# A change to a kernel

A Trainium2 kernel in Tile. Each change is traced through the code before it is run; then its result is given, and at the end why.

## The inputs

From the reference program:

~~~python
D_MODEL = 1024
BATCH = 1
SEQ = 1024
DEPTH = 1
DEC_BATCH = 8
DEC_SEQ = 16
PAST_LEN = 512
CHUNK = 64
EPS = 1e-6
A_CHUNK = 128
A_GROUPS = 8
A_WIDTH = D_MODEL
A_GDIM = A_WIDTH // A_GROUPS
B_HEADS = 4
B_DK = 256
B_DV = 512
B_QK = B_HEADS * B_DK
B_V = B_HEADS * B_DV
ROPE_BASE = 10000.0
SPLITS = (A_WIDTH, 2 * A_WIDTH, 2 * A_WIDTH + B_QK, 2 * A_WIDTH + 2 * B_QK,
          2 * A_WIDTH + 2 * B_QK + B_V, 2 * A_WIDTH + 2 * B_QK + 2 * B_V)
IN_COLS = 2 * A_WIDTH + 2 * B_QK + 2 * B_V + 2 * D_MODEL
P_HEADS = 8
P_NKEYS = 128
P_EXPERTS = P_NKEYS * P_NKEYS
P_DKEY = 256
P_HALF = P_DKEY // 2
P_TOPK = 16
P_BLOCK = 256
kernel_name = "hybrid_sgu_retention_peer_stream_step"
_drawn_inputs = setup_inputs
def setup_inputs(seed: int = 0) -> dict:
    key = jax.random.key(seed)
    ks = jax.random.split(key, 21)
    f = jnp.float32
    nrm = lambda k, shape, scale: jax.random.normal(k, shape, f) * scale
    return {
        "x_prompt": nrm(ks[0], (BATCH, SEQ, D_MODEL), 1.0),
        "x_sample": nrm(ks[1], (DEC_BATCH, DEC_SEQ, D_MODEL), 1.0),
        "state_ret": nrm(ks[2], (DEPTH, DEC_BATCH, B_HEADS, B_DK, B_DV), 0.1),
        "w_in": nrm(ks[3], (DEPTH, D_MODEL, IN_COLS), D_MODEL ** -0.5),
        "w_s": nrm(ks[4], (DEPTH, A_GROUPS, A_CHUNK, A_CHUNK), A_CHUNK ** -0.5),
        "b_s": 1.0 + nrm(ks[5], (DEPTH, A_GROUPS, A_CHUNK), 0.02),
        "g_sgu": 1.0 + nrm(ks[6], (DEPTH, A_WIDTH), 0.02),
        "w_proj_a": nrm(ks[7], (DEPTH, A_WIDTH, D_MODEL), A_WIDTH ** -0.5),
        "w_proj_b": nrm(ks[8], (DEPTH, B_V, D_MODEL), B_V ** -0.5),
        "b_gate": nrm(ks[9], (DEPTH, 2 * D_MODEL), 0.01),
        "w_out": nrm(ks[10], (DEPTH, D_MODEL, D_MODEL), D_MODEL ** -0.5),
        "g_mix": 1.0 + nrm(ks[11], (DEPTH, D_MODEL), 0.02),
        "g_ffn": 1.0 + nrm(ks[12], (DEPTH, D_MODEL), 0.02),
        "w_query": nrm(ks[13], (DEPTH, D_MODEL, P_HEADS * P_DKEY), D_MODEL ** -0.5),
        "sub_keys_1": nrm(ks[14], (DEPTH, P_NKEYS, P_HALF), P_HALF ** -0.5),
        "sub_keys_2": nrm(ks[15], (DEPTH, P_NKEYS, P_HALF), P_HALF ** -0.5),
        "expert_u": nrm(ks[16], (DEPTH, P_EXPERTS, D_MODEL), D_MODEL ** -0.5),
        "expert_v": nrm(ks[17], (DEPTH, P_EXPERTS, D_MODEL), D_MODEL ** -0.5),
        "g_final": 1.0 + nrm(ks[18], (D_MODEL,), 0.02),
    }
def setup_inputs(seed=0):
    import zlib
    import numpy as np
    out = dict(_drawn_inputs(seed))
    spreads = {}
    factors = {'b_s': 8.0,
     'g_sgu': 2.759,
     'b_gate': 8.0,
     'g_ffn': 8.0,
     'w_query': 4.169,
     'sub_keys_1': 4.204,
     'sub_keys_2': 4.248,
     'expert_u': 4.605,
     'expert_v': 4.128,
     'g_final': 2.899}
    for name, (base, spread) in spreads.items():
        noise = np.random.default_rng([zlib.crc32(name.encode()), seed]).standard_normal(out[name].shape)
        drawn = base * np.exp(spread * noise) if base else spread * noise
        out[name] = __import__('jax').numpy.asarray(drawn.astype(out[name].dtype))
    for name, factor in factors.items():
        out[name] = (out[name] * factor).astype(out[name].dtype)
    return out
~~~

## The kernel

This version passes the check below. Parts that the changes do not touch are left out, as marked.

~~~python
from contextlib import ExitStack
import concourse.bass as bass
import concourse.tile as tile
from concourse import mybir
from concourse._compat import with_exitstack
F32 = mybir.dt.float32
F32R = mybir.dt.float32r
BF16 = mybir.dt.bfloat16
I32 = mybir.dt.int32
U32 = mybir.dt.uint32
AF = mybir.ActivationFunctionType
OP = mybir.AluOpType
AX = mybir.AxisListType
P = 128
D = 1024
KD = D // P
NTILE = 9
HEADS, DK, DV = 4, 256, 512
PH, NKEYS, TOPK = 8, 128, 16
HK = PH * TOPK
NB, LS = 8, 16
PAST = 512
EPS = 1e-6
GAMMA = [1.0 - 2.0 ** (-5.0 - h) for h in range(HEADS)]
U_IN, U_PA, U_PB, U_OUT, U_Q, N_UNITS = 0, 80, 88, 104, 112, 128
C_GMIX, C_GSGU, C_BG, C_SK1, C_SK2 = 0, 8, 16, 32, 160
N_VEC = 288
K_KDP, K_EPP, K_DMP, K_TRI, K_IOTA, K_ID = 0, 4, 8, 520, 648, 776
N_CST = 904
S_KDS, S_EPS, S_DMS, S_TRS = 0, 32, 36, 548
N_SMP = 676
GROUPS = [[0], [1, 2, 3, 4], [5, 6, 7, 8]]
JOBS = [("g", 0), ("p", 1), ("g", 2), ("p", 3), ("g", 4), ("p", 7), ("p", 8), ("g", 5), ("g", 6)]
DENSE = [t for kind, t in JOBS if kind == "p"]
TD = len(DENSE) * P
LT = 16
BE = 4
@with_exitstack
def step_kernel(ctx: ExitStack, tc: tile.TileContext, x, state, wall, wst, bs, rows, vec, cst, smp, cosd, sind, euv,
                eud, evd,
                y_p, y_s, st_p, st_s, sgu_s):
    nc = tc.nc
    ctx.enter_context(tc.manual_schedule())
    const = ctx.enter_context(tc.tile_pool(name="const", bufs=1))
    dr = ctx.enter_context(tc.tile_pool(name="dr", bufs=1, space=bass.MemoryType.DRAM))
    peer = ctx.enter_context(tc.tile_pool(name="peer", bufs=1))
    wp = ctx.enter_context(tc.tile_pool(name="wp", bufs=2))
    trunk_sb, trunk_ps = ExitStack(), ExitStack()
    act = trunk_sb.enter_context(tc.tile_pool(name="act", bufs=1))
    gp = trunk_ps.enter_context(tc.tile_pool(name="gp", bufs=2, space=bass.MemoryType.PSUM))
    sp = trunk_ps.enter_context(tc.tile_pool(name="sp", bufs=4, space=bass.MemoryType.PSUM))
    mm, tr = nc.tensor.matmul, nc.tensor.transpose
    cs = const.tile([P, N_CST], F32, name="cs")
    nc.sync.dma_start(cs, cst)
    vc = const.tile([P, N_VEC], F32, name="vc")
    nc.sync.dma_start(vc, vec)
    ident = cs[:, K_ID:K_ID + P]
    sk = [vc[:, C_SK1:C_SK1 + P], vc[:, C_SK2:C_SK2 + P]]
    hb = const.tile([P, 16], F32, name="hb")
    nc.vector.tensor_scalar(hb, vc[:, C_BG:C_BG + 16], 0.5, None, op0=OP.mult)
    epst = const.tile([P, 1], F32, name="epst")
    nc.vector.memset(epst, EPS)
    gfin = const.tile([P, D], F32, name="gfin")
    nc.sync.dma_start(gfin, row_bcast(rows, 2))
    xsp, tsp, ssp = [], [], []
    for i in range(NTILE):
        xsp.append(dr.tile([P, D], F32, name=f"xsp{i}"))
        tsp.append(dr.tile([P, D], F32, name=f"tsp{i}"))
        ssp.append(dr.tile([P, PH, 2 * P], F32, name=f"ssp{i}"))
    pdr = dr.tile([TD // LT, P, NKEYS * LT], F32, name="pdr")
    iota = const.tile([P, TOPK], BF16, name="iota")
    nc.vector.tensor_copy(iota, cs[:, K_IOTA:K_IOTA + TOPK])
    stsp = [dr.tile([P, 2, DV], F32, name=f"stsp{h}") for h in range(HEADS)]
    order = []
    for g in range(len(GROUPS)):
        for h in range(HEADS):
            for b in (8 + h, 12 + h, 16 + 2 * h, 17 + 2 * h, 24 + 2 * h, 25 + 2 * h):
                order += [U_IN + 2 * b, U_IN + 2 * b + 1]
# ... lines 79 to 86 left out
        order += [U_OUT + i for i in range(8)] + [U_Q + i for i in range(16)]
    per = len(order) // len(GROUPS)
    whole = lambda n: len(GROUPS[n // per]) == 1
    NRAW, NPART, NBK = 2, 3, 3
    wst_ = {"take": 0, "load": 0, "split": 0}
    raws, parts = {}, {}
    def load(n):
        u, whole_tag = order[n], ("wraw", "whi", "wlo")[n % 3]
        t = wp.tile([P, 4, 256], F32, name="wraw", **({"tag": whole_tag} if whole(n) else {}),
                    bufs=NPART if whole(n) and n % 3 else NRAW)
        nc.sync.dma_start(t, wall[u])
        return t
    def take():
        n = wst_["take"]
        wst_["take"] += 1
        while wst_["split"] < min(n + 2, len(order)):
# ... lines 103 to 110 left out
            else:
                hi = wp.tile([P, 4, 256], F32R, name="whi", bufs=NPART)
                lo = wp.tile([P, 4, 256], F32R, name="wlo", bufs=NPART)
# ... lines 114 to 118 left out
    def products(w, a):
        return [(w[0], a[0])] if len(a) == 1 else [(w[0], a[0]), (w[1], a[0]), (w[0], a[1])]
    late = []
    def store(out, src, after=2):
        late.append([after, out, src])
    def flush(all_=False):
        for e in late:
            e[0] -= 1
        while late and (all_ or late[0][0] <= 0):
            _, out, src = late.pop(0)
            nc.sync.dma_start(out, src)
    def mm_us(n, parts=3):
        return n / 2400.0 * (4 if parts == 1 else 1)
    def gemm_f(acts, T, base, nk=2):
        ps = gp.tile([P, 2, 512], F32, name="gps")
# ... lines 134 to 144 left out
    def gemm_t(acts, nt, base):
        ps = gp.tile([P, 4, 256], F32, name="gps")
# ... lines 147 to 157 left out
        return ps[:, :nt]
    def split(parts, src, scale=None):
        if scale is None:
            nc.scalar.copy(parts[0], src)
        else:
            nc.scalar.activation(parts[0], src, AF.Copy, scale=scale)
        if len(parts) == 1:
            return
        if scale is None:
            nc.vector.tensor_tensor(parts[1], src, parts[0].bitcast(F32), op=OP.subtract)
        else:
            nc.vector.scalar_tensor_tensor(parts[1], src, scale, parts[0].bitcast(F32), op0=OP.mult, op1=OP.subtract)
    def sumsq(src, dst):
        junk = gp.tile([P, D], F32, name="gps")
        nc.scalar.activation(junk, src, AF.Square, accum_out=dst)
    def rstd_of(r, ssq, n, bias):
        nc.scalar.activation(r, ssq, AF.Sqrt, scale=1.0 / n, bias=bias)
        nc.vector.reciprocal(r, r)
    def pair_tiles(pool, T, tag, k=KD):
        return [pool.tile([P, k, T], F32R if T > P else F32, name=f"{tag}{j}", tag=f"{tag}{j}")
                for j in range(2 if T > P else 1)]
    def trunk(gi):
        tl = GROUPS[gi]
        nt = len(tl)
        T = nt * P
        sample = tl[0] == 0
        hT = pair_tiles(act, T, "h")
        with tc.tile_pool(name="p0", bufs=1) as pl:
            xt = pl.tile([P, nt, D], F32, name="xt")
            ss = pl.tile([P, 4], F32, name="ss")
# ... lines 188 to 193 left out
            for k in range(KD):
                ps = sp.tile([P, 512], F32, name="sps")
# ... lines 196 to 199 left out
        with tc.tile_pool(name="pm", bufs=1) as pm:
            pb = pm.tile([P, KD, T], F32, name="pb")
            with tc.tile_pool(name="p1", bufs=1) as pl:
                yield from retention(pl, tl, nt, T, sample, hT, pb)
            with tc.tile_pool(name="p2", bufs=1) as pl:
# ... lines 205 to 208 left out
        with tc.tile_pool(name="p3", bufs=1) as py:
            tT = pair_tiles(py, T, "y")
            with tc.tile_pool(name="p4", bufs=1) as pl:
                yield from project(pl, tl, nt, T, mT, tT)
                flush(True)
            with tc.tile_pool(name="p5", bufs=1) as pl:
                yield from query(pl, tl, nt, T, tT)
                flush(True)
    def retention(pl, tl, nt, T, sample, hT, pb):
        cosT = pl.tile([P, T], F32, name="cosT")
        sinT = pl.tile([P, T], F32, name="sinT")
        nc.sync.dma_start(cosT, cosd[:, tl[0] * P:tl[0] * P + T])
        nc.sync.dma_start(sinT, sind[:, tl[0] * P:tl[0] * P + T])
        cos2 = cosT[:, None, :].to_broadcast([P, 2, T])
        sin2 = sinT[:, None, :].to_broadcast([P, 2, T])
        if sample:
            cm = pl.tile([P, S_TRS], F32, name="cm")
            nc.sync.dma_start(cm, smp[:, :S_TRS])
            qm = pl.tile([P, 2, NB, 2 * LS], F32, name="qm")
            nc.vector.memset(qm, 0.0)
        def rotary(ps, name):
            a = pl.tile([P, 2, T], F32, name=name)
            b = pl.tile([P, 2, T], F32, name="rot", tag="sg")
            nc.vector.tensor_tensor(a, ps, cos2, op=OP.mult)
            nc.vector.tensor_tensor(b, ps, sin2, op=OP.mult)
            nc.vector.tensor_tensor(a[:, 0], a[:, 0], b[:, 1], op=OP.subtract)
            nc.vector.tensor_tensor(a[:, 1], a[:, 1], b[:, 0], op=OP.add)
            return a
        def finish(o):
            ybT = pair_tiles(pl, T, "y", 4)
            for i in range(nt):
                ps = sp.tile([P, 4, P], F32, name="sps")
                for k in range(4):
                    tr(ps[:, k], o[:, i, k * P:(k + 1) * P], ident)
                split([t[:, :, i * P:(i + 1) * P] for t in ybT], ps)
            return ybT
        def merge_b(ybT, h):
            for cb in range(4):
                dst = pb[:, 2 * cb:2 * cb + 2]
                if h == HEADS - 1:
                    th = pl.tile([P, 2, T], F32, name="th", tag="sg")
# ... lines 250 to 261 left out
        for h in range(HEADS):
# ... lines 263 to 267 left out
            v = pl.tile([P, nt, DV], F32, name="v")
# ... lines 269 to 271 left out
            sc = pl.tile([P, nt, P], F32, name="sc")
            kt = pl.tile([P, nt, 256], F32, name="kt")
            for i, t in enumerate(tl):
                cols = slice(i * P, (i + 1) * P)
                ps = sp.tile([P, 512], F32, name="sps")
# ... lines 277 to 282 left out
                if t == 0:
                    nc.scalar.copy(kt[:, i], ps[:, P:3 * P])
                    for c in range(2):
                        qv = q[:, c, cols].rearrange("p (b a l) -> p b a l", a=2, l=LS)
                        dv = qm[:, c].rearrange("p (b a) m -> p b a m", a=2)
                        for a in range(2):
                            nc.vector.tensor_copy(dv[:, :, a, a * LS:(a + 1) * LS], qv[:, :, a])
                else:
                    nc.scalar.activation(kt[:, i], ps[:, P:3 * P], AF.Copy, scale=cs[:, K_KDP + h:K_KDP + h + 1])
                yield 0.6
            ss = pl.tile([P, 4], F32, name="ss", bufs=2)
            S = None
            if tl[0] > 1:
                S = pl.tile([P, 2, DV], F32, name="S")
                nc.sync.dma_start(S, stsp[h])
            for i, t in enumerate(tl):
                cols = slice(i * P, (i + 1) * P)
                po = sp.tile([P, DV], F32, name="sps")
                if t == 0:
                    mm(po, sc[:, i], v[:, i], start=True, stop=False)
                    for b in range(NB):
                        c0 = S_KDS + h * NB + b
                        for c in range(2):
                            Sb = pl.tile([P, DV], F32, name="Sb", bufs=6)
                            nc.sync.dma_start(Sb, state[b, h, c * P:(c + 1) * P])
                            kb = pl.tile([P, P], F32, name="kb", bufs=2)
                            nc.scalar.activation(kb, kt[:, i, c * P:(c + 1) * P], AF.Copy, scale=cm[:, c0:c0 + 1])
                            pu = sp.tile([P, DV], F32, name="sps")
                            mm(pu, kb, v[:, i], start=True, stop=True)
                            r = 2 * LS * (b // 2)
                            mm(po[r:r + 2 * LS], qm[:, c, b], Sb, start=False, stop=b % 2 == 1 and c == 1)
                            nc.vector.scalar_tensor_tensor(Sb, Sb, GAMMA[h] ** LS, pu, op0=OP.mult, op1=OP.add)
                            store(st_s[b, h, c * P:(c + 1) * P], Sb, 1)
                        yield 3.5
                else:
                    mm(po, sc[:, i], v[:, i], start=True, stop=S is None)
                    pus = []
                    for c in range(2):
                        pu = sp.tile([P, DV], F32, name="sps")
                        mm(pu, kt[:, i, c * P:(c + 1) * P], v[:, i], start=True, stop=True)
                        pus.append(pu)
                    if S is not None:
                        for c in range(2):
                            mm(po, q[:, c, cols], S[:, c], start=False, stop=c == 1)
                        for c in range(2):
                            nc.vector.scalar_tensor_tensor(S[:, c], S[:, c], GAMMA[h] ** P, pus[c],
                                                           op0=OP.mult, op1=OP.add)
                    else:
                        S = pl.tile([P, 2, DV], F32, name="S")
# ... lines 332 to 340 left out
            rr = pl.tile([P, 4], F32, name="rr", bufs=2)
            ep, e = (cm, S_EPS + h) if sample else (cs, K_EPP + h)
            rstd_of(rr[:, :nt], ss[:, :nt], DV, ep[:, e:e + 1])
            for j in range(2):
                ps = yield from gemm_t(hT, nt, U_IN + 2 * (24 + 2 * h + j))
                sg = pl.tile([P, nt, 256], F32, name="sg", tag="sg")
# ... lines 347 to 354 left out
    def gating(pl, tl, nt, T, sample, hT, pb):
        va = pl.tile([P, nt, D], F32, name="va")
        wsb = {}
        if sample:
            trs = pl.tile([P, P], F32, name="trs")
            nc.sync.dma_start(trs, smp[:, S_TRS:S_TRS + P])
            w16 = pl.tile([P, 8, LS], F32, name="w16")
            for n in range(NB):
                nc.sync.dma_start(w16[n * LS:(n + 1) * LS], wst[:, :LS, :LS].rearrange("g m n -> m g n"))
        def prefetch_ws(g):
            if g < 8:
                bsb = pl.tile([P, P], F32, name="bsb", bufs=2)
                nc.sync.dma_start(bsb, row_bcast(bs, slice(g, g + 1)))
                ws = pl.tile([P, P], F32, name="ws", bufs=2)
                if sample:
                    r16 = lambda a: a.rearrange("p (b l) -> p b l", l=LS)
                    nc.vector.tensor_tensor(r16(ws), r16(trs), w16[:, g, None, :].to_broadcast([P, NB, LS]), op=OP.mult)
                else:
                    nc.sync.dma_start(ws, wst[g])
                    nc.vector.tensor_tensor(ws, ws, cs[:, K_TRI:K_TRI + P], op=OP.mult)
                wsb[g] = ws, bsb
# ... lines 376 to 380 left out
        ss = pl.tile([P, 4], F32, name="ss")
# ... lines 382 to 385 left out
        if sample:
            for j in range(2):
                cols = slice(j * 512, (j + 1) * 512)
                grow = pl.tile([P, 512], F32, name="grow", bufs=2)
# ... lines 390 to 393 left out
        for b in range(4):
            ups = yield from gemm_f(hT, T, U_IN + 2 * b)
            for c in range(2):
                g = 2 * b + c
                uT = pl.tile([P, T], F32, name="uT", bufs=2)
# ... lines 399 to 401 left out
                ps = sp.tile([P, 512], F32, name="sps")
                for i, t in enumerate(tl):
                    mm(ps[:, i * P:(i + 1) * P], va[:, i, g * P:(g + 1) * P], ws, start=True, stop=True)
                yt = pl.tile([P, T], F32, name="yt")
# ... lines 406 to 413 left out
        for cb in range(4):
            ps = yield from gemm_f(hT, T, U_IN + 2 * (32 + cb))
            th = []
            for c in range(2):
                j = 2 * cb + c
                th.append(pl.tile([P, T], F32, name="th", tag="uT", bufs=2))
# ... lines 420 to 425 left out
    def project(pl, tl, nt, T, mT, tT):
        grow = pl.tile([P, D], F32, name="grow")
        nc.sync.dma_start(grow, row_bcast(rows, 1))
        x1 = pl.tile([P, nt, D], F32, name="x1")
# ... lines 430 to 435 left out
        ss = pl.tile([P, 4], F32, name="ss")
        for i, t in enumerate(tl):
            sumsq(x1[:, i], ss[:, i:i + 1])
            rstd_of(ss[:, i:i + 1], ss[:, i:i + 1], D, epst)
            tt = pl.tile([P, D], F32, name="tt", bufs=2)
            nc.vector.scalar_tensor_tensor(tt, x1[:, i], ss[:, i:i + 1], grow, op0=OP.mult, op1=OP.mult)
            store(xsp[t], x1[:, i])
            store(tsp[t], tt, 1)
            for j in range(2):
                ps = sp.tile([P, 4, P], F32, name="sps")
# ... lines 446 to 449 left out
    def query(pl, tl, nt, T, tT):
        def scores(h, qh):
            for i, t in enumerate(tl):
                ps = sp.tile([P, 2, P], F32, name="sps")
                for c in range(2):
                    mm(ps[:, c], qh[:, c, i * P:(i + 1) * P], sk[c], start=True, stop=True)
                st = pl.tile([P, 2, P], F32, name="st", bufs=2 * nt)
                nc.scalar.copy(st, ps)
                store(ssp[t][:, h], st.rearrange("p a b -> p (a b)"), 1)
        prev = None
        for h in range(PH):
            qh = pl.tile([P, 2, T], F32, name="qh", bufs=2)
            nc.scalar.copy(qh, (yield from gemm_f(tT, T, U_Q + 2 * h)))
            if prev:
                scores(*prev)
# ... lines 465 to 468 left out
    GB, AHEAD, LAG = 4, 2, 1
    PACE = [4.2]
    ready = set()
    T_ = {}
    def topk_units(kind, t):
        d = T_[t] = {}
        if kind == "g":
            d["x"] = peer.tile([P, D], F32, name="tx", bufs=2)
            nc.sync.dma_start(d["x"], tsp[t])
            d["acc"] = peer.tile([P, D], F32, name="acc", bufs=2)
            nc.sync.dma_start(d["acc"], xsp[t])
            d["idx"] = peer.tile([P, HK], I32, name="idx", bufs=2)
            d["s"] = peer.tile([P, HK], F32, name="sdot", bufs=2)
        d["w"] = peer.tile([P, HK], F32, name="w", bufs=2)
        v12 = peer.tile([P, 2, PH, TOPK], F32, name="v12")
        i12 = peer.tile([P, 2, PH, TOPK], BF16, name="i12")
        tmp = peer.tile([P, P], F32, name="ktmp")
        sc = {}
        def load_s(h):
            if h < PH:
                sc[h] = peer.tile([P, 2 * P], F32, name="s12", bufs=2)
                nc.sync.dma_start(sc[h], ssp[t][:, h])
        def top16(src, tmp, v, ix):
            nc.vector.max(v[:, :8], src)
            nc.vector.max_index(ix[:, :8], v[:, :8], src)
            nc.vector.match_replace(tmp, v[:, :8], src, -3.0e38)
            nc.vector.max(v[:, 8:], tmp)
            nc.vector.max_index(ix[:, 8:], v[:, 8:], tmp)
        load_s(0)
        load_s(1)
        for h in range(PH):
            iu = peer.tile([P, 2, TOPK], U32, name="iu")
            for c in range(2):
                top16(sc[h][:, c * P:(c + 1) * P], tmp, v12[:, c, h], iu[:, c])
            nc.vector.tensor_copy(i12[:, :, h], iu)
            load_s(h + 2)
            yield 2.5
        cand = peer.tile([P, PH, 64], F32, name="cand", tag="oh")
        lo = 0
        for i0, i1, nj in ((0, 1, 16), (1, 4, 8), (4, 8, 4), (8, 16, 1)):
            ni = i1 - i0
            nc.vector.tensor_tensor(cand[:, :, lo:lo + ni * nj].rearrange("p h (i j) -> p h i j", j=nj),
                                    v12[:, 0, :, i0:i1, None].to_broadcast([P, PH, ni, nj]),
                                    v12[:, 1, :, None, :nj].to_broadcast([P, PH, ni, nj]), op=OP.add)
            lo += ni * nj
        vals = peer.tile([P, PH, TOPK], F32, name="vals")
        pos = peer.tile([P, PH, TOPK], U32, name="pos")
        for h in range(PH):
            top16(cand[:, h], tmp[:, :64], vals[:, h], pos[:, h])
# ... lines 518 to 521 left out
        pf, fi = (peer.tile([P, HK], F32, name=n) for n in ("pf", "fi"))
        sh = peer.tile([P, HK], U32, name="sh")
        ij = peer.tile([P, 2, HK], BF16, name="ij")
        ts, stt, tt = nc.vector.tensor_scalar, nc.vector.scalar_tensor_tensor, nc.vector.tensor_tensor
        nc.vector.tensor_copy(pf, pos)
        ts(sh, pos, 3, None, op0=OP.logical_shift_right)
        ts(fi, sh, -1.0, 0.0, op0=OP.add, op1=OP.max)
        ts(sh, pos, 2, None, op0=OP.logical_shift_right)
        stt(fi, sh, -6.0, fi, op0=OP.add, op1=OP.max)
        stt(fi, pf, -48.0, fi, op0=OP.add, op1=OP.max)
        nc.vector.tensor_copy(ij[:, 0], fi)
        tt(pf, pf, fi, op=OP.subtract)
        m = peer.tile([P, HK], F32, name="m", tag="sh")
        for lim, mul, out in ((8.0, 3.0, pf), (4.0, 4.0, pf), (1.0, 8.0, ij[:, 1])):
            ts(m, fi, lim, mul, op0=OP.min, op1=OP.mult)
            tt(out, pf, m, op=OP.subtract)
        yield 2.0
        e = d["e"] = peer.tile([P, 2, HK], F32, name="e12")
        for c in range(2):
            for q in range(2):
                n, hh = HK // 2, PH // 2
                hs = slice(q * n, (q + 1) * n)
                oh = peer.tile([P, n, TOPK], BF16, name="oh")
# ... lines 545 to 550 left out
        if kind == "g":
            stt(m, e[:, 0], float(NKEYS), e[:, 1], op0=OP.mult, op1=OP.add)
            nc.vector.tensor_copy(d["idx"], m)
        w3 = d["w"].rearrange("p (h k) -> p h k", k=TOPK)
        sm = peer.tile([P, PH], F32, name="sm")
        tt(w3, vals, vals[:, :, 0:1].to_broadcast([P, PH, TOPK]), op=OP.subtract)
        nc.scalar.activation(d["w"], d["w"], AF.Exp)
        nc.vector.tensor_reduce(sm, w3, axis=AX.X, op=OP.add)
        nc.vector.reciprocal(sm, sm)
        tt(w3, w3, sm[:, :, None].to_broadcast([P, PH, TOPK]), op=OP.mult)
        yield 1.0
    queue = []
    def dots(t, j, b):
        d = T_[t]
        nc.vector.tensor_tensor_reduce(out=b[:, :D], in0=b[:, :D], in1=d["x"], op0=OP.mult, op1=OP.add,
                                       scale=1.0, scalar=0.0, accum_out=d["s"][:, j:j + 1])
        nc.scalar.activation(d["s"][:, j:j + 1], d["s"][:, j:j + 1], AF.Gelu_apprx_tanh)
        nc.scalar.activation(d["s"][:, j:j + 1], d["s"][:, j:j + 1], AF.Copy, scale=d["w"][:, j:j + 1])
    def gathered(n_left):
        if len(queue) > AHEAD and queue[AHEAD] is not None:
            dots(*queue[AHEAD])
        if len(queue) > AHEAD + LAG:
            last = queue.pop()
            if last is not None:
                t, j, b = last
                d = T_[t]
                nc.vector.scalar_tensor_tensor(d["acc"], b[:, D:], d["s"][:, j:j + 1], d["acc"], op0=OP.mult, op1=OP.add)
                if j == HK - 1:
                    out_norm(d["acc"], d["x"], t)
                    del T_[t]
    def gather(t):
        d = T_[t]
        for j in range(HK):
            b = peer.tile([P, 2 * D], F32, name="gat", bufs=GB)
            nc.gpsimd.indirect_dma_start(out=b, out_offset=None, in_=euv,
                                         in_offset=bass.IndirectOffsetOnAxis(ap=d["idx"][:, j:j + 1], axis=0))
            queue.insert(0, (t, j, b))
            gathered(1)
            yield PACE[0]
    def drain():
        for _ in range(AHEAD + LAG + 1):
            queue.insert(0, None)
            gathered(0)
        queue.clear()
    def expand(t):
        d = T_.pop(t)
        ps = sp.tile([P, 3, P], F32, name="sps")
        tr(ps[:, 0], d["e"][:, 0], ident)
        tr(ps[:, 1], d["e"][:, 1], ident)
        tr(ps[:, 2], d["w"], ident)
        eT = peer.tile([P, 3, P], F32, name="eT")
        nc.scalar.copy(eT, ps)
        io = cs[:, K_IOTA:K_IOTA + P]
        st = None
        def products(c, ab):
            nonlocal st
            if c % 2 == 0:
                st = peer.tile([P, NKEYS, LT], F32, name="gat", bufs=GB)
            for q in range(2):
                ps = sp.tile([P, 4, P], F32, name="sps")
                for j in range(4):
                    mm(ps[:, j], ab[:, 0, 4 * q + j], ab[:, 1, 4 * q + j], start=True, stop=True)
                k = 8 * (c % 2) + 4 * q
                nc.scalar.copy(st[:, :, k:k + 4].rearrange("p e t -> p t e"), ps)
            if c % 2:
                nc.gpsimd.dma_start(pdr[DENSE.index(t) * (P // LT) + c // 2], st.rearrange("p e t -> p (e t)"))
        last = None
        for c in range(2 * P // LT):
            ab = peer.tile([P, 2, 8, P], F32, name="gat", bufs=GB)
            nc.vector.tensor_tensor(ab[:, 1], eT[:, 1, 8 * c:8 * c + 8, None].to_broadcast([P, 8, P]),
                                    io[:, None, :].to_broadcast([P, 8, P]), op=OP.is_equal)
            for j in range(8):
                k = 8 * c + j
                nc.vector.tensor_scalar(ab[:, 0, j], io, eT[:, 0, k:k + 1], eT[:, 2, k:k + 1],
                                        op0=OP.is_equal, op1=OP.mult)
            if last:
                products(*last)
            last = c, ab
            yield 4.0
        products(*last)
    def out_norm(acc, junk, t):
        r = peer.tile([P, 1], F32, name="rfin")
        nc.scalar.activation(junk, acc, AF.Square, accum_out=r)
        rstd_of(r, r, D, epst)
        nc.vector.scalar_tensor_tensor(acc, acc, r, gfin, op0=OP.mult, op1=OP.mult)
        nc.sync.dma_start(y_s if t == 0 else y_p[t - 1], acc)
    expanded = set()
    def jobs():
        pre = None
        for n, (kind, t) in enumerate(JOBS):
            if pre is None:
                while t not in ready:
                    yield None
                pre = topk_units(kind, t)
            for c in pre:
                yield c
            pre = None
            i = 0
            nxt = JOBS[n + 1] if n + 1 < len(JOBS) else (None, None)
            for c in (gather if kind == "g" else expand)(t):
                yield c
                i += 1
                if nxt[1] in ready and i % (4 if kind == "g" else 1) == 0:
                    if pre is None:
                        pre = topk_units(*nxt)
                    next(pre, None)
            if kind == "p":
                expanded.add(t)
            elif nxt[0] != "g":
                drain()
    side = jobs()
    tm = ts = 0.0
    def run_side(limit):
        nonlocal ts
        while ts < limit:
            try:
                c = next(side)
            except StopIteration:
                return
            if c is None:
                ts = limit
                return
            ts += c
    def advance(c):
        nonlocal tm
        tm += c
        flush()
        run_side(tm)
    for gi in range(len(GROUPS)):
        for c in trunk(gi):
            advance(c)
        ready.update(GROUPS[gi])
    trunk_sb.close()
    dq = ctx.enter_context(tc.tile_pool(name="dq", bufs=1))
    dense_sb = ExitStack()
    dt = dense_sb.enter_context(tc.tile_pool(name="dt", bufs=1))
    prep = ExitStack()
    dx = prep.enter_context(tc.tile_pool(name="dx", bufs=2))
    tT = [dt.tile([P, KD, TD], F32R, name=f"tT{j}") for j in range(2)]
    for n, t in enumerate(DENSE):
        xt = dx.tile([P, D], F32, name="dx")
        nc.sync.dma_start(xt, tsp[t])
        for j in range(2):
            ps = sp.tile([P, 4, P], F32, name="sps")
            for k in range(4):
                tr(ps[:, k], xt[:, (4 * j + k) * P:(4 * j + k + 1) * P], ident)
            split([w[:, 4 * j:4 * j + 4, n * P:(n + 1) * P] for w in tT], ps)
    while len(expanded) < len(DENSE):
        c = next(side)
# ... lines 700 to 703 left out
    dp = dense_sb.enter_context(tc.tile_pool(name="dp", bufs=1))
    dps = ctx.enter_context(tc.tile_pool(name="dps", bufs=1, space=bass.MemoryType.PSUM))
    outs = [(n, j) for j in range(2) for n in range(len(DENSE))]
    held, blocked = outs[:6], outs[6:]
    res = {o: dps.tile([P, 512], F32, name=f"res{o[0]}{o[1]}") for o in held}
    oacc = {o: dq.tile([P, 512], F32, name=f"oacc{o[0]}{o[1]}") for o in blocked}
    eu, ev, G, raw = {}, {}, {}, {}
    pt = None
    def fetch(e):
        if e < NKEYS:
            for name, src in (("eu", eud), ("ev", evd)):
                raw[name, e] = wp.tile([P, D], F32, name="wraw", bufs=NRAW)
                nc.sync.dma_start(raw[name, e], src[e].rearrange("p k e -> p (k e)") if name == "eu" else src[e])
    def split_u(e):
        if e < NKEYS:
            eu[e] = [wp.tile([P, D], F32R, name=n, bufs=NPART) for n in ("whi", "wlo")]
            split(eu[e], raw.pop(("eu", e)))
    def split_v(e):
        r = raw.pop(("ev", e))
        ev[e] = []
        for j in range(2):
            h = [dp.tile([P, 512], F32R, name=f"ev{j}{m}", bufs=(2, NBK + 1)[j]) for m in range(2)]
            split(h, r[:, 512 * j:512 * j + 512])
            ev[e].append(h)
    def value(ps, o, e, start, stop):
        n, j = o
        g, w = [p[:, n * P:(n + 1) * P] for p in G[e]], ev[e][j]
        pr = [(g[0], w[0]), (g[0], w[1]), (g[1], w[0])]
        for i, (x, y) in enumerate(pr):
            mm(ps, x, y, start=start and i == 0, stop=stop and i == 2)
    def block(o, es):
        ps = dps.tile([P, 512], F32, name="blk")
        for e in es:
            value(ps, o, e, e == es[0], e == es[-1])
        if es[0] == 0:
            nc.vector.tensor_copy(oacc[o], ps)
        else:
            nc.vector.tensor_tensor(oacc[o], oacc[o], ps, op=OP.add)
# ... lines 742 to 745 left out
    for e in range(NKEYS + 1):
        if e < NKEYS:
            if e % BE == 0:
                pt = dp.tile([P, TD // LT, BE, LT], F32, name="pt", bufs=2)
                nc.sync.dma_start(pt.rearrange("p c e t -> p c (e t)"),
                                  pdr[:, :, e * LT:(e + BE) * LT].rearrange("c p f -> p c f"))
            ps = dps.tile([P, TD], F32, name="S")
# ... lines 753 to 760 left out
            a = dp.tile([P, TD], F32, name="a", bufs=2)
# ... lines 762 to 764 left out
            G[e] = [dp.tile([P, TD], F32R, name=f"g{m}", bufs=NBK + 1) for m in range(2)]
# ... lines 766 to 769 left out
        if e:
            for o in held:
                value(res[o], o, e - 1, e == 1, e == NKEYS)
            if e % NBK == 0 or e == NKEYS:
                es = list(range((e - 1) // NBK * NBK, e))
                if len(blocked) > 0:
                    block(blocked[0], es)
                if len(blocked) > 1:
                    todo.append((blocked[1], es))
            advance(us)
    while todo:
        block(*todo.pop())
    dense_sb.close()
    dx = ctx.enter_context(tc.tile_pool(name="dz", bufs=2))
    for n, t in enumerate(DENSE):
        xt = dx.tile([P, D], F32, name="dx")
        nc.sync.dma_start(xt, xsp[t])
        for j in range(2):
            h = slice(512 * j, 512 * j + 512)
            nc.vector.tensor_tensor(xt[:, h], xt[:, h], oacc[n, j] if (n, j) in oacc else res[n, j], op=OP.add)
        out_norm(xt, dx.tile([P, D], F32, name="djunk"), t)
    run_side(1e9)
def row_bcast(a, r, cols=None):
    v = a[r] if cols is None else a[r, cols]
    return bass.AP(tensor=v.tensor, offset=v.offset, ap=[[0, P]] + [list(p) for p in v.ap])
def constants():
    import numpy as np
# ... lines 797 to 799 left out
    same = (m[:, None] // LS) == (m[None, :] // LS)
    tri = m[None, :] >= m[:, None]
    for h in range(HEADS):
        g = GAMMA[h]
        c[:, K_KDP + h] = g ** (P - 1 - m) / 16
        c[:, K_EPP + h] = EPS / g ** (2 * (m + 1))
        c[:, K_DMP + h * P:K_DMP + (h + 1) * P] = np.where(tri, g ** (-(m[:, None] + 1)) / 16, 0)
        for b in range(NB):
            d[:, S_KDS + h * NB + b] = np.where(m // LS == b, g ** (LS - 1 - m % LS) / 16, 0)
        d[:, S_EPS + h] = EPS / g ** (2 * (m % LS + 1))
        d[:, S_DMS + h * P:S_DMS + (h + 1) * P] = np.where(tri & same, g ** (-(m[:, None] % LS + 1)) / 16, 0)
    c[:, K_TRI:K_TRI + P] = tri
    d[:, S_TRS:S_TRS + P] = tri & same
    c[:, K_IOTA:K_IOTA + P] = m
# ... lines 814 to 816 left out
    ang = (pos.astype(np.float32)[None, :] * inv[:, None]).astype(f)
    return [v.astype(np.float32) for v in (c, d, np.cos(ang), np.sin(ang))]
def units(w):
    r, c = w.shape
    return w.reshape(r // 512, 4, P, c // 256, 256).transpose(3, 0, 2, 1, 4).reshape(-1, P, 4, 256)
_OUTS = [((8, P, D), "float32"), ((P, D), "float32"), ((HEADS, DK, DV), "float32"),
         ((NB, HEADS, DK, DV), "float32"), ((P, D), "float32")]
_SHAPES = [(1, 1024, D), (NB, LS, D), (1, 1, HEADS, DK, DV), (1, NB, HEADS, DK, DV), (1, NB, LS, D)]
def kernel(**inputs):
# ... lines 826 to 847 left out
    for name, v in ins.items():
        v = np.ascontiguousarray(v)
        arrays[f"in_{name}_dram"] = v
        args.append(nc.dram_tensor(f"in_{name}_dram", v.shape, mybir.dt.from_np(v.dtype), kind="ExternalInput").ap())
    for i, (shape, dtype) in enumerate(_OUTS):
        dt = mybir.dt.from_np(np.dtype(dtype))
        args.append(nc.dram_tensor(f"out_{i}_dram", shape, dt, kind="ExternalOutput").ap())
# ... lines 855 to 859 left out
~~~

## The check

Each version is built for the chip and then run in the instruction-level simulator with its race detector on. The run must end, and the outputs must be finite and agree with the reference within bounds. A version can fail by a data race, a semaphore race, a deadlock, NaN or inf, wrong values, a read of memory that it has not written, or a refusal by the build. The simulator fills memory that was never written with NaN and refuses most reads of bytes that still belong to an earlier tile. Tile gives a tile its slot at its first write; tiles of one tag take their slots in the order in which the code first writes them, while other ready work may be reordered; a deadlock over slots is found when the kernel is built.

## Change 1, to the kernel above

~~~diff
--- before.py
+++ after.py
@@ -30,8 +30,8 @@
 S_KDS, S_EPS, S_DMS, S_TRS = 0, 32, 36, 548
 N_SMP = 676
 GROUPS = [[0], [1, 2, 3, 4], [5, 6, 7, 8]]
-JOBS = [("g", 0), ("p", 1), ("g", 2), ("p", 3), ("g", 4), ("p", 7), ("p", 8), ("g", 5), ("g", 6)]
-DENSE = [t for kind, t in JOBS if kind == "p"]
+GATHER, DENSE = [0, 1, 2, 5, 6], [3, 4, 7, 8]
+LATE = [t for t in DENSE if t in GROUPS[-1]]
 TD = len(DENSE) * P
 LT = 16
 BE = 4
@@ -60,8 +60,6 @@
     nc.vector.tensor_scalar(hb, vc[:, C_BG:C_BG + 16], 0.5, None, op0=OP.mult)
     epst = const.tile([P, 1], F32, name="epst")
     nc.vector.memset(epst, EPS)
-    gfin = const.tile([P, D], F32, name="gfin")
-    nc.sync.dma_start(gfin, row_bcast(rows, 2))
     xsp, tsp, ssp = [], [], []
     for i in range(NTILE):
         xsp.append(dr.tile([P, D], F32, name=f"xsp{i}"))
@@ -69,7 +67,7 @@
         ssp.append(dr.tile([P, PH, 2 * P], F32, name=f"ssp{i}"))
     pdr = dr.tile([TD // LT, P, NKEYS * LT], F32, name="pdr")
     iota = const.tile([P, TOPK], BF16, name="iota")
-    nc.vector.tensor_copy(iota, cs[:, K_IOTA:K_IOTA + TOPK])
+    nc.scalar.mul(iota, cs[:, K_IOTA:K_IOTA + TOPK], -1.0)
     stsp = [dr.tile([P, 2, DV], F32, name=f"stsp{h}") for h in range(HEADS)]
     order = []
     for g in range(len(GROUPS)):
@@ -224,6 +222,13 @@
         if sample:
             cm = pl.tile([P, S_TRS], F32, name="cm")
             nc.sync.dma_start(cm, smp[:, :S_TRS])
+            Sbs = {}
+            def load_state(n):
+                for m in range(n if n > 6 else 0, min(n + 1, HEADS * NB * 2)):
+                    Sbs[m] = pl.tile([P, DV], F32, name="Sb", bufs=12)
+                    j, c = divmod(m, 2)
+                    nc.sync.dma_start(Sbs[m], state[j % NB, j // NB, c * P:(c + 1) * P])
+            load_state(5)
             qm = pl.tile([P, 2, NB, 2 * LS], F32, name="qm")
             nc.vector.memset(qm, 0.0)
         def rotary(ps, name):
@@ -303,8 +308,8 @@
                     for b in range(NB):
                         c0 = S_KDS + h * NB + b
                         for c in range(2):
-                            Sb = pl.tile([P, DV], F32, name="Sb", bufs=6)
-                            nc.sync.dma_start(Sb, state[b, h, c * P:(c + 1) * P])
+                            load_state(2 * (h * NB + b) + c + 6)
+                            Sb = Sbs.pop(2 * (h * NB + b) + c)
                             kb = pl.tile([P, P], F32, name="kb", bufs=2)
                             nc.scalar.activation(kb, kt[:, i, c * P:(c + 1) * P], AF.Copy, scale=cm[:, c0:c0 + 1])
                             pu = sp.tile([P, DV], F32, name="sps")
@@ -312,7 +317,7 @@
                             r = 2 * LS * (b // 2)
                             mm(po[r:r + 2 * LS], qm[:, c, b], Sb, start=False, stop=b % 2 == 1 and c == 1)
                             nc.vector.scalar_tensor_tensor(Sb, Sb, GAMMA[h] ** LS, pu, op0=OP.mult, op1=OP.add)
-                            store(st_s[b, h, c * P:(c + 1) * P], Sb, 1)
+                            nc.gpsimd.dma_start(st_s[b, h, c * P:(c + 1) * P], Sb)
                         yield 3.5
                 else:
                     mm(po, sc[:, i], v[:, i], start=True, stop=S is None)
@@ -455,7 +460,11 @@
                     mm(ps[:, c], qh[:, c, i * P:(i + 1) * P], sk[c], start=True, stop=True)
                 st = pl.tile([P, 2, P], F32, name="st", bufs=2 * nt)
                 nc.scalar.copy(st, ps)
-                store(ssp[t][:, h], st.rearrange("p a b -> p (a b)"), 1)
+                st = st.rearrange("p a b -> p (a b)")
+                if t in LATE:
+                    top_keys(t, h, st)
+                else:
+                    store(ssp[t][:, h], st, 1)
         prev = None
         for h in range(PH):
             qh = pl.tile([P, 2, T], F32, name="qh", bufs=2)
@@ -470,6 +479,23 @@
     PACE = [4.2]
     ready = set()
     T_ = {}
+    def top16(src, tmp, v, ix):
+        nc.vector.max(v[:, :8], src)
+        nc.vector.max_index(ix[:, :8], v[:, :8], src)
+        nc.vector.match_replace(tmp, v[:, :8], src, -3.0e38)
+        nc.vector.max(v[:, 8:], tmp)
+        nc.vector.max_index(ix[:, 8:], v[:, 8:], tmp)
+    early = {}
+    def top_keys(t, h, src):
+        if t not in early:
+            early[t] = (peer.tile([P, 2, PH, TOPK], F32, name="v12", bufs=1 + len(LATE)),
+                        peer.tile([P, 2, PH, TOPK], BF16, name="i12", bufs=1 + len(LATE)))
+        v12, i12 = early[t]
+        tmp = peer.tile([P, P], F32, name="ktmp")
+        iu = peer.tile([P, 2, TOPK], U32, name="iu")
+        for c in range(2):
+            top16(src[:, c * P:(c + 1) * P], tmp, v12[:, c, h], iu[:, c])
+        nc.vector.tensor_copy(i12[:, :, h], iu)
     def topk_units(kind, t):
         d = T_[t] = {}
         if kind == "g":
@@ -479,30 +505,21 @@
             nc.sync.dma_start(d["acc"], xsp[t])
             d["idx"] = peer.tile([P, HK], I32, name="idx", bufs=2)
             d["s"] = peer.tile([P, HK], F32, name="sdot", bufs=2)
-        d["w"] = peer.tile([P, HK], F32, name="w", bufs=2)
-        v12 = peer.tile([P, 2, PH, TOPK], F32, name="v12")
-        i12 = peer.tile([P, 2, PH, TOPK], BF16, name="i12")
+        d["w"] = peer.tile([P, HK], F32, name="w", bufs=3)
         tmp = peer.tile([P, P], F32, name="ktmp")
         sc = {}
         def load_s(h):
             if h < PH:
                 sc[h] = peer.tile([P, 2 * P], F32, name="s12", bufs=2)
                 nc.sync.dma_start(sc[h], ssp[t][:, h])
-        def top16(src, tmp, v, ix):
-            nc.vector.max(v[:, :8], src)
-            nc.vector.max_index(ix[:, :8], v[:, :8], src)
-            nc.vector.match_replace(tmp, v[:, :8], src, -3.0e38)
-            nc.vector.max(v[:, 8:], tmp)
-            nc.vector.max_index(ix[:, 8:], v[:, 8:], tmp)
-        load_s(0)
-        load_s(1)
-        for h in range(PH):
-            iu = peer.tile([P, 2, TOPK], U32, name="iu")
-            for c in range(2):
-                top16(sc[h][:, c * P:(c + 1) * P], tmp, v12[:, c, h], iu[:, c])
-            nc.vector.tensor_copy(i12[:, :, h], iu)
-            load_s(h + 2)
-            yield 2.5
+        if t not in early:
+            load_s(0)
+            load_s(1)
+            for h in range(PH):
+                top_keys(t, h, sc[h])
+                load_s(h + 2)
+                yield 2.5
+        v12, i12 = early.pop(t)
         cand = peer.tile([P, PH, 64], F32, name="cand", tag="oh")
         lo = 0
         for i0, i1, nj in ((0, 1, 16), (1, 4, 8), (4, 8, 4), (8, 16, 1)):
@@ -566,7 +583,8 @@
                                        scale=1.0, scalar=0.0, accum_out=d["s"][:, j:j + 1])
         nc.scalar.activation(d["s"][:, j:j + 1], d["s"][:, j:j + 1], AF.Gelu_apprx_tanh)
         nc.scalar.activation(d["s"][:, j:j + 1], d["s"][:, j:j + 1], AF.Copy, scale=d["w"][:, j:j + 1])
-    def gathered(n_left):
+    ends = []
+    def gathered():
         if len(queue) > AHEAD and queue[AHEAD] is not None:
             dots(*queue[AHEAD])
         if len(queue) > AHEAD + LAG:
@@ -576,8 +594,12 @@
                 d = T_[t]
                 nc.vector.scalar_tensor_tensor(d["acc"], b[:, D:], d["s"][:, j:j + 1], d["acc"], op0=OP.mult, op1=OP.add)
                 if j == HK - 1:
-                    out_norm(d["acc"], d["x"], t)
+                    ends.append([3, out_norm(d["acc"], d["x"], t)])
                     del T_[t]
+        for e in ends:
+            e[0] -= 1
+        if ends and ends[0][0] == 0:
+            ends.pop(0)[1]()
     def gather(t):
         d = T_[t]
         for j in range(HK):
@@ -585,12 +607,12 @@
             nc.gpsimd.indirect_dma_start(out=b, out_offset=None, in_=euv,
                                          in_offset=bass.IndirectOffsetOnAxis(ap=d["idx"][:, j:j + 1], axis=0))
             queue.insert(0, (t, j, b))
-            gathered(1)
+            gathered()
             yield PACE[0]
     def drain():
-        for _ in range(AHEAD + LAG + 1):
+        for _ in range(AHEAD + LAG + 4):
             queue.insert(0, None)
-            gathered(0)
+            gathered()
         queue.clear()
     def expand(t):
         d = T_.pop(t)
@@ -598,8 +620,10 @@
         tr(ps[:, 0], d["e"][:, 0], ident)
         tr(ps[:, 1], d["e"][:, 1], ident)
         tr(ps[:, 2], d["w"], ident)
-        eT = peer.tile([P, 3, P], F32, name="eT")
-        nc.scalar.copy(eT, ps)
+        eT = peer.tile([P, 4, P], F32, name="eT")
+        nc.scalar.mul(eT[:, :2], ps[:, :2], -1.0)
+        nc.scalar.copy(eT[:, 2], ps[:, 2])
+        nc.scalar.mul(eT[:, 3], ps[:, 2], -1.0)
         io = cs[:, K_IOTA:K_IOTA + P]
         st = None
         def products(c, ab):
@@ -621,43 +645,68 @@
                                     io[:, None, :].to_broadcast([P, 8, P]), op=OP.is_equal)
             for j in range(8):
                 k = 8 * c + j
-                nc.vector.tensor_scalar(ab[:, 0, j], io, eT[:, 0, k:k + 1], eT[:, 2, k:k + 1],
-                                        op0=OP.is_equal, op1=OP.mult)
+                if j % 2:
+                    nc.vector.tensor_scalar(ab[:, 0, j], io, eT[:, 0, k:k + 1], eT[:, 2, k:k + 1],
+                                            op0=OP.is_equal, op1=OP.mult)
+                else:
+                    nc.scalar.activation(ab[:, 0, j], io, AF.Square, scale=-1.0, bias=eT[:, 0, k:k + 1])
+                    nc.scalar.activation(ab[:, 0, j], ab[:, 0, j], AF.Relu, scale=eT[:, 3, k:k + 1],
+                                         bias=eT[:, 2, k:k + 1])
             if last:
                 products(*last)
             last = c, ab
             yield 4.0
         products(*last)
     def out_norm(acc, junk, t):
-        r = peer.tile([P, 1], F32, name="rfin")
+        r = peer.tile([P, 1], F32, name="rfin", bufs=2)
         nc.scalar.activation(junk, acc, AF.Square, accum_out=r)
         rstd_of(r, r, D, epst)
-        nc.vector.scalar_tensor_tensor(acc, acc, r, gfin, op0=OP.mult, op1=OP.mult)
-        nc.sync.dma_start(y_s if t == 0 else y_p[t - 1], acc)
+        nc.sync.dma_start(junk, row_bcast(rows, 2))
+        def end():
+            nc.vector.scalar_tensor_tensor(acc, acc, r, junk, op0=OP.mult, op1=OP.mult)
+            nc.sync.dma_start(y_s if t == 0 else y_p[t - 1], acc)
+        return end
     expanded = set()
     def jobs():
-        pre = None
-        for n, (kind, t) in enumerate(JOBS):
-            if pre is None:
-                while t not in ready:
-                    yield None
-                pre = topk_units(kind, t)
-            for c in pre:
-                yield c
-            pre = None
-            i = 0
-            nxt = JOBS[n + 1] if n + 1 < len(JOBS) else (None, None)
-            for c in (gather if kind == "g" else expand)(t):
-                yield c
-                i += 1
-                if nxt[1] in ready and i % (4 if kind == "g" else 1) == 0:
-                    if pre is None:
-                        pre = topk_units(*nxt)
-                    next(pre, None)
-            if kind == "p":
-                expanded.add(t)
-            elif nxt[0] != "g":
-                drain()
+        left, wait = list(GATHER), [t for t in DENSE]
+        cur = pre = gen = None
+        while left or wait or cur:
+            due = next((t for t in wait if t in ready), None)
+            if gen is None and due is not None:
+                gen = "p", due, topk_units("p", due)
+            if gen is None and left and left[0] in ready and pre is None:
+                gen = "g", left[0], topk_units("g", left.pop(0))
+            if gen:
+                kind, t, units = gen
+                n = 1 if kind == "p" and t in LATE else 4
+                c = None
+                for _ in range(n if cur is None else 1):
+                    c = next(units, None)
+                    if c is None:
+                        break
+                    yield c
+                if c is None:
+                    gen = None
+                    if kind == "g":
+                        pre = t
+                    else:
+                        drain()
+                        for c in expand(t):
+                            yield c
+                        wait.remove(t)
+                        expanded.add(t)
+            if cur is None and pre is not None:
+                cur, pre = gather(pre), None
+            if cur:
+                for _ in range(4 if gen is None or gen[1] not in LATE else 1):
+                    c = next(cur, None)
+                    if c is None:
+                        cur = None
+                        break
+                    yield c
+            elif gen is None and pre is None:
+                yield None
+        drain()
     side = jobs()
     tm = ts = 0.0
     def run_side(limit):
@@ -696,7 +745,7 @@
                 tr(ps[:, k], xt[:, (4 * j + k) * P:(4 * j + k + 1) * P], ident)
             split([w[:, 4 * j:4 * j + 4, n * P:(n + 1) * P] for w in tT], ps)
     while len(expanded) < len(DENSE):
-        c = next(side)
+        c = next(side) or 0.0
         ts += c
         tm += c
     prep.close()
@@ -787,7 +836,7 @@
         for j in range(2):
             h = slice(512 * j, 512 * j + 512)
             nc.vector.tensor_tensor(xt[:, h], xt[:, h], oacc[n, j] if (n, j) in oacc else res[n, j], op=OP.add)
-        out_norm(xt, dx.tile([P, D], F32, name="djunk"), t)
+        out_norm(xt, dx.tile([P, D], F32, name="djunk"), t)()
     run_side(1e9)
 def row_bcast(a, r, cols=None):
     v = a[r] if cols is None else a[r, cols]
@@ -810,7 +859,7 @@
         d[:, S_DMS + h * P:S_DMS + (h + 1) * P] = np.where(tri & same, g ** (-(m[:, None] % LS + 1)) / 16, 0)
     c[:, K_TRI:K_TRI + P] = tri
     d[:, S_TRS:S_TRS + P] = tri & same
-    c[:, K_IOTA:K_IOTA + P] = m
+    c[:, K_IOTA:K_IOTA + P] = -m
     c[:, K_ID:K_ID + P] = np.eye(P)
     pos = np.concatenate([PAST + np.arange(P) % LS, np.arange((NTILE - 1) * P)]).astype(f)
     inv = (1.0 / 10000.0 ** (np.arange(P) / (P - 1.0))).astype(np.float32)
~~~

### Trace

1. The hunks in order.
- `JOBS` becomes `GATHER = [0,1,2,5,6]`, `DENSE = [3,4,7,8]`, `LATE = [7,8]`.
- The `gfin` tile goes; the final norm row is now loaded by DMA in `out_norm`. `iota` is built with a multiply by -1.
- Retention: `load_state` prefetches `Sb` with bufs 12, and the `st_s` stores move to the gpsimd queue.
- `scores`: tiles 7 and 8 call `top_keys` instead of storing to `ssp`.
- `top16` and `top_keys` are hoisted; `v12`/`i12` get 3 slots and `w` gets 3.
- `out_norm` returns `end`, and `gathered` runs it later through `ends`. `drain` makes 7 trips.
- `expand`: negated `eT`, four rows, half the one-hots on ScalarE.
- `jobs` is rewritten; `K_IOTA` holds -m.

2. One-hot arithmetic. `io` is -m and `eT[:, :2]` is -e, so `is_equal` still matches at m = e. The ScalarE path computes Square(-1·(-m) + (-e)) = (m-e)², then Relu(-w·(m-e)² + w). That gives w at distance 0 and, since w is a softmax weight and non-negative, 0 at distance 1 or more. `eT[:, 3]` is written by `nc.scalar.mul(eT[:, 3], ps[:, 2], -1.0)` before use. The bf16 `iota` is +m again. The Trainium skill gives ACTIVATE as `func(scale * in + bias)` with per-partition operands, so the form is legal. Closed.

3. State prefetch. `load_state(5)` runs m = 0..5. The first trip, h=b=c=0, calls `load_state(6)`. Since `n if n > 6 else 0` gives 0, m = 0..6 are loaded, so 0..5 are loaded twice into new tiles. Is that harmful? The first six tiles have the DMA as their only accessor, so they can be released when it lands. That makes 13 tiles over 12 slots, the thirteenth taking an orphan's slot. Trip n=7 loads only 7; the trip with index 57 loads 63; after that the ranges are empty. The index maps b = j%8, h = j//8 and `pop(2*(h*NB+b)+c)` agree. This is wasted traffic, with right values.

4. The store of `Sb` on gpsimd follows the VectorE update of that same tile. No gather sits on gpsimd before group 0 is ready, and a load six ahead needs only a tile finished about six trips earlier. No cycle there.

5. Permanent space: `v12` +2048 bytes, `i12` +1024, `w` +512, `eT` +512, `gfin` -4096. This nets to zero apart from `rfin`. `Sb` adds 12 KiB only in the sample group, where T is 128. The total cannot be formed from the printed lines.

6. `v12`: tiles 7 and 8 may hold two slots, and one generator at a time uses the third, since `jobs` holds a single `gen`. `t not in early` is tested after group 2 is ready, so tiles 7 and 8 skip `ssp`, which is never written for them. `ktmp` has one slot. A call of `top_keys` from the trunk inside another tile's `cand` loop would matter if the left-out lines after that loop's `top16` yield; this stays open.

7. `drain` inside a running gather. The queue holds three entries, newest first: [n, n-1, n-2]. Insert None: dots n-1, pop n-2. Next: dots n, pop n-1. Third: pop n. Each gather gets one dot and one accumulate, then the queue clears and gathering resumes. The `gat` slots are free for `expand`. Closed.

8. Slots of `tx` and `acc`, 2 each. Can a third gather tile want a slot while the one two back is unfinished? The sequence is 0, 1, 2, 5, 6. Take the end of gather 2 with tile 5 ranked already: `pre = 5`, no dense tile left.
- While `pre` is 5, `left[0] in ready and pre is None` fails, so tile 6 cannot start. `cur` becomes None when gather 2 is exhausted.
- The next round does `cur, pre = gather(pre), None`, and `gen is None` makes `range(4)`.
- The queue is [2:127, 2:126, 2:125]. Gather 5:0 dots 126 and pops 125. 5:1 dots 127 and pops 126. 5:2 pops 127, so `ends.append([3, out_norm(...)])`, and the decrement in the same call leaves 2. 5:3 leaves 1.
- Four steps are done. `end()` would run in the fifth call, at 5:4.

9. The following round has `gen` None, `left[0]` = 6 ready, `pre` None. `gen = "g", 6, ...` and `c = next(units, None)` runs the body to its first yield: `nc.sync.dma_start(d["x"], tsp[t])` into a third `tx`, then `d["acc"]`, then `load_s(0)`, `load_s(1)`, then `top_keys`. The live tiles are `tx`(2), which `end` still reads as `junk`, and `tx`(5). Likewise `acc`(2) is still to be normed and stored, and `acc`(5) is in use.

10. What frees them comes later: the `scalar_tensor_tensor(acc, acc, r, junk, ...)` in `end`, then `nc.sync.dma_start(y_s if t == 0 else y_p[t - 1], acc)`. The DMA into `acc`(6) needs that store complete, and the store stands behind it on the same sync queue. VectorE is caught too: `top_keys` reads `sc[0]`, whose load is behind the blocked DMAs, and `end`'s VectorE instruction is behind `top_keys`. The Trainium skill states that the VectorE queue is strict FIFO.

11. Could reordering rescue it? If the y store and the norm were hoisted above the loads of tile 6, it would not hang. The kernel enters `tc.manual_schedule()`, and its `late`/`flush` delays exist to place stores on the sync queue by hand, which points to code order being kept. In code order the cycle is closed.

12. Is it reached on any timing? If gather 2 ends before tile 5 is ranked, its last three entries just stay in the queue, and gather 5 then starts with the same four steps. If a dense `drain` clears an earlier pair, such as 1 against 5, the pair 2 against 6 still has no dense tile between: the dense tiles are due first, and tile 5 starts only when none is due. The old code never met this: its only adjacent gathers were 5 and 6, and tile 4's were drained before.

13. `out_norm` in the tail calls `end` at once, with `junk` refilled after the Square writes it. Tile tracks that dependency, so the norm row is right.

14. Weighing: the repeated prefetch is harmless and the `ktmp` overlap depends on time. The slot cycle over `tx` and `acc` at tile 6 arises on every path of `jobs`, and the build looks for just that. The forecast is a deadlock over slots; the remaining doubt is whether the builder may hoist `end`.

Verdict before the run: it deadlocks (chance of passing: 22 in 100).

### Result

The version deadlocked.

~~~text
DeadlockException: Deadlock detected!
Tile gat_25752 (needed by I-25755, InstDMACopy from kernel.py::607) is waiting for a slot of tag 'gat' (without tag= or offset=, a tile's tag is its name) of pool 'peer' (bufs=4); all of that tag's slots are held by gat_25589, gat_25597, gat_25628, gat_25742.
Tile tx_25684 (needed by I-25685, InstDMACopy from kernel.py::503) is waiting for a slot of tag 'tx' (without tag= or offset=, a tile's tag is its name) of pool 'peer' (bufs=2); all of that tag's slots are held by tx_13858, tx_20682.
Tile blk_25816 (needed by I-25817, InstMatmult from kernel.py::782) is waiting for a slot of tag 'blk' (without tag= or offset=, a tile's tag is its name) of pool 'dps' (bufs=1); all of that tag's slots are held by blk_25731.
If the tiles on a line above must be live at the same time, raise bufs= for their tag or give some of them another tag.
  line 904, in kernel: with tile.TileContext(nc) as tc:
~~~

## Trying a fix

Steps 8 to 11 found this. The `tx` line names that third tile, `tx_25684`, against `tx_13858` and `tx_20682`; the `gat` and `blk` waits follow. Ranking must wait until fewer than two gather tiles are unfinished, pending `ends` included; a third slot would cost space.

~~~diff
--- before.py
+++ after.py
@@ -675,5 +675,5 @@
             if gen is None and due is not None:
                 gen = "p", due, topk_units("p", due)
-            if gen is None and left and left[0] in ready and pre is None:
+            if gen is None and left and left[0] in ready and pre is None and len(ends) + sum(u in GATHER for u in T_) < 2:
                 gen = "g", left[0], topk_units("g", left.pop(0))
             if gen:
~~~

The loads of tile 6 now follow the `end` and y store of tile 2, so the slot wait points backwards in code order. While the gate holds, `cur` still runs and empties `ends`, so `jobs` cannot stall. No buffer grows. A fault hidden behind the deadlock, such as a race or a wrong value in the rewritten parts, is the remaining risk; a pass is likelier than not. Chance of passing: 77 in 100.

The patched version produced NaN or inf.

~~~text
output 0 (1, 1024, 1024): relative error nan (under 2e-2 is asked for); farthest at (0, 640, 0): nan for -0.45318403840065; 131072 of 1048576 elements are not finite
output 1 (8, 16, 1024): relative error 1.992e-05 (under 2e-2 is asked for); farthest at (7, 4, 579): -0.1731077879667282 for -0.1721920520067215
output 2 (1, 1, 4, 256, 512): relative error 1.052e-05 (under 2e-2 is asked for); farthest at (0, 0, 3, 130, 252): -0.13619691133499146 for -0.1360345482826233
output 3 (1, 8, 4, 256, 512): relative error 6.629e-06 (under 2e-2 is asked for); farthest at (0, 3, 1, 130, 503): -0.6529903411865234 for -0.6529553532600403
output 4 (1, 8, 16, 1024): relative error 8.835e-07 (under 2e-2 is asked for); farthest at (0, 3, 4, 90): 17.31989288330078 for 17.319849014282227
~~~

### A second try, on top of the first

The deadlock of the first try is gone and a fault that it hid now shows. The 131072 non-finite elements are 128 × 1024, one tile, first at row 640 = 5 × 128, which is `y_p[5]`, tile 6, the last entry of `GATHER`. `left.pop(0)` empties `left` when its ranking starts. The ranking likely ends while `cur` still gathers tile 5, which leaves `pre = 6`. When that gather is exhausted, `cur = None`, and the new `while left or wait or cur:` sees three empty values. The loop ends, `drain()` finishes tile 5, and tile 6 is never gathered, so its output is never written. Earlier tiles were saved by the entries still in `left`. The loop must also count `pre` and `gen`; `pre` may be 0, hence the test against None.

~~~diff
--- before.py
+++ after.py
@@ -671,5 +671,5 @@
         left, wait = list(GATHER), [t for t in DENSE]
         cur = pre = gen = None
-        while left or wait or cur:
+        while left or wait or cur or gen or pre is not None:
             due = next((t for t in wait if t in ready), None)
             if gen is None and due is not None:
~~~

With `pre = 6` the loop takes one more round, starts `gather(6)` and runs its 128 steps, whose first calls also finish tile 5; the closing `drain` finishes tile 6. The loop still ends, since `gen` and `pre` both become None. The new risk is 128 more gathers beside the dense loop or in the tail, whose slot order over `gat` and `rfin` has not been exercised. The other outputs already agree, so a pass is likely. Chance of passing: 86 in 100.

The patched version passed the check.

The run confirms that both edits together pass the check; it was not on a chip. They cure both faults: tile 6 is ranked only after tile 2's `end`, and a ranked tile is always gathered. The first edit gives up the start of tile 6's ranking in that one round. The edit that mends the deadlock, which was the change's own and not the first try's, was also run alone, and that run had no deadlock. Whether tile 6's ranking ends before gather 5 does, as the second try holds likely, rests on left-out lines; if it did not, `gen` would still hold tile 6 and the unmended condition would end the loop just the same. The one-slot `ktmp` of step 6 caused no deadlock in the patched version, since the build would have found it; taking `tmp` inside the `cand` loop would remove the doubt for another pacing of `jobs`, unless the left-out lines use `tmp` too.

## Why change 1 failed

Two rules decide the case. A third tile of a two-slot tag gets a slot only after the last use of one of the two that hold the slots, so that last use must be able to go ahead without waiting for the third tile's first write. Before the change `out_norm` issued the last uses of `tx` and `acc`, the y store included, in the call that popped the tile. The change put the norm, which now also reads `tx`, and the store behind a count of later calls, and the new `jobs` writes a third tile before that count runs out.

The second rule is that a loop's condition has to count every place where a tile can wait, except those that are emptied after the loop, as `queue` and `ends` are by the closing `drain()`. A tile moves from `left` to `gen`, then `pre`, then `cur`, and the new `while` tested neither of the middle two. `JOBS` was walked by a `for`, which ran each entry's gather or expansion in full, so no ranked tile could be dropped.

On a chip. The build stops while the instructions are being ordered, so no program exists and nothing reaches a chip.

The trace in hindsight. The forecast of a deadlock was right, and steps 8 to 10 decided it. The order that step 11 inferred is borne out by the result.

Step 14's "on every path of `jobs`" is false, as is step 12's claim that the pair 2 against 6 has no dense tile between on any timing. If gather 2 has ended before the last dense tile expands, `drain()` finishes it and frees its `tx` (not run). Step 1's "half the one-hots on ScalarE" holds for `ab[:, 0]` alone; `ab[:, 1]` stays on VectorE.

Step 6 left the `ktmp` overlap open because it rests on left-out lines. The patched version passed with it unchanged, so no deadlock arises from it there; that does not exclude it under another pacing of `jobs`.

The trace missed the second fault. It read the rewritten `jobs` for slots and not for its end, where `pre` can still hold 6. The first try's run showed it as one tile of output that is not finite.

To carry over. When a change defers the last use of a slotted tile, step the code to the next first write that needs its slot and check that the deferred use comes before it, or at least that nothing the use needs waits behind that write. When a change rewrites the loop that hands out work, step it to its end and check that each variable that can still hold work is counted in its condition or emptied after it.
